# A change to a kernel

A Trainium2 kernel in raw Bass. Each change is traced through the code before it is run; then its result is given, and at the end why.

## The inputs

From the reference program:

~~~python
D_MODEL = 1024
BATCH = 1
SEQ = 256
DEPTH = 1
CHUNK = 64
D_MIX = D_MODEL
ATTN_HEADS = 8
ATTN_KV_HEADS = 2
HEAD_DIM = 64
ATTN_GROUP = ATTN_HEADS // ATTN_KV_HEADS
WINDOW = 128
WIN_CHUNKS = WINDOW // CHUNK
BAND = (WIN_CHUNKS + 1) * CHUNK
D_ATTN = ATTN_HEADS * HEAD_DIM
D_KV = ATTN_KV_HEADS * HEAD_DIM
POOL_WINDOWS = (2, 4, 8, 16)
POOL_GROUPS = len(POOL_WINDOWS)
D_POOL = D_MIX - D_ATTN
POOL_GROUP_DIM = D_POOL // POOL_GROUPS
D_IN = D_ATTN + 2 * D_KV + D_POOL
REL_BUCKETS = 32
REL_MAX_DIST = 128
PEER_KEYS = 128
PEER_EXPERTS = PEER_KEYS * PEER_KEYS
PEER_HEADS = 8
PEER_TOPK = 16
PEER_QDIM = 256
PEER_HALF = PEER_QDIM // 2
PEER_TOKEN_BLOCK = 128
EPS = 1e-6
NEG_INF = -1e30
N_HEADS = 8
HEAD_DIM_2 = D_MODEL // N_HEADS
ATTN_WIDTH = N_HEADS * HEAD_DIM_2
ROT_DIM = HEAD_DIM_2 // 4
ROPE_THETA = 500000.0
MOBA_BLOCK = 256
MOBA_TOPK = 3
Q_CHUNK = 32
LRU_WIDTH = D_MODEL
LRU_BLOCKS = 4
LRU_BLOCK_WIDTH = LRU_WIDTH // LRU_BLOCKS
CONV_WIDTH = 4
LRU_C = 8.0
def setup_inputs(seed=0):
    out = dict(first_inputs(seed))
    for name, value in second_inputs(seed + 1).items():
        if name != "x":
            out[name + "_2"] = value
    return out
def setup_inputs(seed=0):
    import zlib
    import numpy as np
    out = dict(_drawn_inputs(seed))
    spreads = {}
    factors = {'norm1_g': 3.441,
     'q_norm_g': 8.0,
     'k_norm_g': 8.0,
     'attn_sinks': 8.0,
     'pool_scale': 11.863,
     'norm2_g': 56.696,
     'b_rg_a_2': 64.0,
     'b_rg_i_2': 64.0,
     'rel_bias': 3.382,
     'attn_pre_norm_2': 6.232,
     'attn_post_norm_2': 32.027,
     'conv_b_2': 43.223,
     'mlp_pre_norm_2': 28.8,
     'mlp_post_norm_2': 33.855}
    for name, (base, spread) in spreads.items():
        noise = np.random.default_rng([zlib.crc32(name.encode()), seed]).standard_normal(out[name].shape)
        drawn = base * np.exp(spread * noise) if base else spread * noise
        out[name] = jnp.asarray(drawn.astype(out[name].dtype))
    for name, factor in factors.items():
        out[name] = (out[name] * factor).astype(out[name].dtype)
    return out
~~~

## The kernel

This version passes the check below. Parts that the changes do not touch are left out, as marked.

~~~python
import math
from contextlib import ExitStack
import numpy as np
import concourse.bass as bass
from concourse import mybir
F32 = mybir.dt.float32
F32R = mybir.dt.float32r
U32 = mybir.dt.uint32
ALU = mybir.AluOpType
ACT = mybir.ActivationFunctionType
AX = mybir.AxisListType.X
P = 128
SEQ = 256
NT = SEQ // P
D = 1024
NC_ = D // P
# ... lines 17 to 19 left out
HEADS = 8
# ... lines 21 to 27 left out
PH = 8
TOPK = 16
NKEYS = 128
SLOTS = NT * TOPK
# ... lines 32 to 36 left out
AHEAD = 3
QUERIES_FIRST = 2
SLOTS_PER_QUERY = 6
GRING = 8
W_Q, W_KV, W_P, W_OUT, W_PQ = 0, 4, 6, 10, 18
# ... lines 42 to 48 stand in the diff
C_N1, C_PS, C_AP, C_CW, C_CB, C_BA, C_BI, C_LAM, C_MP, C_QG, C_END = 0, 8, 12, 20, 52, 60, 68, 76, 84, 92, 94
def bc(ap, axis, n):
    a = ap.unsqueeze(axis)
    shape = list(a.shape)
    shape[axis] = n
    return a.broadcast_to(shape)
# ... lines 55 to 65 stand in the diff
    ctx = ExitStack()
    with ctx:
        def sb(name, shape, dt=F32):
            return ctx.enter_context(nc.sbuf_tensor(name, shape, dt))
        def sem(name):
            return ctx.enter_context(nc.semaphore(name))
        ps = ctx.enter_context(nc.psum_tensor("ps", [P, 8, 512], F32))
        def banks(b, n=1):
            return ps[:, b:b + n, :].rearrange("p b n -> p (b n)")
        ring = sb("ring", [P, RING, 1024])
        x = sb("x", [P, NT, D])
        xn = sb("xn", [P, NT, D])
# ... lines 78 to 87 left out
        pq_hl = sb("pq_hl", [P, 2, 2, NC_, P], F32R)
        sb("arena2_upper", [P, 2048])
        bias = sb("bias", [P, HEADS, SEQ])
        causal = sb("causal", [P, SEQ])
        prob = sb("prob", [P, 3072])
        row_gain = sb("row_gain", [P, D])
        ident = sb("ident", [P, P])
        cols = sb("cols", [P, C_END])
        sinks = sb("sinks", [P, HEADS])
# ... lines 97 to 102 stand in the diff
        eps_col = sb("eps_col", [P, 1])
        root = sb("root", [P, NT])
        rinv = sb("rinv", [P, NT])
        qk_ss = sb("qk_ss", [P, 2 * 10])
# ... lines 107 to 116 left out
        def view(buf, at, *dims):
# ... lines 118 to 174 left out
        ex = sb("ex", [P, 2, NT, TOPK])
        exs = sb("exs", [P, 2, NT])
        exr = sb("exr", [P, 2, NT])
        gates = sb("gates", [P, 2, SLOTS])
        acts = sb("acts", [P, 2 * SLOTS])
        gel = sb("gel", [P, 2 * SLOTS])
        wts = sb("wts", [P, 2 * SLOTS])
        rel_dram = nc.dram_tensor("rel_scratch", (HEADS, REL_N), F32).ap()
        x_ld = [sem(f"x_ld{t}") for t in range(NT)]
        cols_ld, sinks_ld, pool_ld, row_ld, cst_ld, subk_ld = map(
            sem, ("cols_ld", "sinks_ld", "pool_ld", "row_ld", "cst_ld", "subk_ld"))
        rel_st, bias_ld, out_st = map(sem, ("rel_st", "bias_ld", "out_st"))
        w_ready = [sem(f"w_ready{i}") for i in range(RING)]
        w_used, w_hi, w_lo, rgw_ld = map(sem, ("w_used", "w_hi", "w_lo", "rgw_ld"))
# ... lines 189 to 194 stand in the diff
            sem, ("qksq_done", "v1_done", "qkms", "qkroot", "qkinv_s", "qn_done"))
        rg_done, proj_evac, gated_evac = map(sem, ("rg_done", "proj_evac", "gated_evac"))
        qkT_done, qkT_evac = sem("qkT_done"), sem("qkT_evac")
        pool_mm, q_pool_done, band_mm, pool_evac, pool_lo = map(
            sem, ("pool_mm", "q_pool_done", "band_mm", "pool_evac", "pool_lo"))
        q0_mm, q0_rows, q0_turned, q0_evac = map(sem, ("q0_mm", "q0_rows", "q0_turned", "q0_evac"))
        sc0_done, sc0_evac, half_sq = map(sem, ("sc0_done", "sc0_evac", "half_sq"))
        s_done, s_evac, mx_step, negm_done, exp_done, den_step, p_done = map(
            sem, ("s_done", "s_evac", "mx_step", "negm_done", "exp_done", "den_step", "p_done"))
        pT_done, pT_evac, pv_done, aT_done, aT_lo = map(
            sem, ("pT_done", "pT_evac", "pv_done", "aT_done", "aT_lo"))
        mix_added = sem("mix_added")
        spx, spa = sem("spx"), sem("spa")
        sc_done, sc_evac = sem("sc_done"), sem("sc_evac")
        tk, half_decoded = sem("tk"), sem("half_decoded")
        ex_done, gates_done = sem("ex_done"), sem("gates_done")
        uv_ready = [sem(f"uv_ready{i}") for i in range(GRING)]
        dots_done, gel_done, w_done, diag_made, v_used = map(
            sem, ("dots_done", "gel_done", "w_done", "diag_made", "v_used"))
        x2_done = sem("x2_done")
        v2_act, v2_dve = sem("v2_act"), sem("v2_dve")
        swap_ld = [sem(f"swap_ld{n}") for n in range(2)]
        rope_step, rope_done, g_evac = map(sem, ("rope_step", "rope_done", "g_evac"))
        conv_step, a_done, th_done, lru_step, sqrt_done, hl_done, hid_sq = map(
            sem, ("conv_step", "a_done", "th_done", "lru_step", "sqrt_done", "hl_done", "hid_sq"))
        hl_hi, hl_lo = sem("hl_hi"), sem("hl_lo")
        gt_step, merged_done, sums_done = sem("gt_step"), sem("merged_done"), sem("sums_done")
        post_step, hid_done = map(sem, ("post_step", "hid_done"))
        def tr_banks(k, t):
            return banks(0 if k == 1 else 2 * t, 2)
        def small(k, t):
            at = 448 + 16 * k + 8 * t
            return banks(7)[:, at:at + HEADS]
# ... lines 228 to 230 left out
        def split_pair(n):
            if n in (W_P + 2, W_P + 3):
                return pq_hl[:, n - W_P - 2]
            if n in (W_PQ, W_PQ + 1):
# ... lines 235 to 242 stand in the diff
        def raw(n):
            return ring[:, n % RING, :].rearrange("p (c n) -> p c n", n=P)
        def scores_of(h):
            return sc_all[:, h, :] if h else sc_head0
        def turn_cols(n, count):
            at = n % (2 * SLOTS)
            return slice(at, at + count)
        def uv_slot(n):
            return uv_ring[:, uv_at[n % GRING], :]
        def hold(eng, s, value):
            eng.wait_ge(s, value)
            eng.sem_inc(passed[eng.engine], 1)
        passed = {nc.gpsimd.engine: sem("passed_pool"), nc.vector.engine: sem("passed_dve")}
        block = ctx.enter_context(nc.Block())
        @block.sync
        def _(sp_):
            for t in range(NT):
                sp_.dma_start(x[:, t, :], A["x"][:, t, :]).then_inc(x_ld[t], 16)
            for n in range(RING):
                sp_.dma_start(ring[:, n, :], A["weights"][n]).then_inc(w_ready[n], 16)
            def next_weight(n):
                sp_.wait_ge(w_lo, n - RING + 1)
                sp_.dma_start(ring[:, n % RING, :], A["weights"][n]).then_inc(w_ready[n % RING], 16)
            sp_.dma_start(sinks[:], A["sinks"].broadcast_to([P, HEADS])).then_inc(sinks_ld, 16)
            for n in range(RING, W_X2):
# ... lines 268 to 277 left out
                if n == 10:
                    sp_.dma_start(row_gain[:], A["norm2_g"].broadcast_to([P, D])).then_inc(row_ld, 16)
                if n == 12:
                    sp_.dma_start(subk[:], A["subkeys"]).then_inc(subk_ld, 16)
            last = PH * SLOTS - 1
            sp_.wait_ge(uv_ready[last % GRING], 16 * (last // GRING + 1))
            with sp_.Fori(0, (W_END - W_X2) // RING) as j:
                for s in range(RING):
                    n = W_X2 + s
                    sp_.wait_ge(w_lo, j * RING + (n - RING + 1))
                    sp_.dma_start(ring[:, n % RING, :], A["weights"][j * RING + n]).then_inc(w_ready[n % RING], 16)
        @block.gpsimd
        def _(pool):
# ... lines 291 to 293 left out
            pool.memset(eps_col[:], EPS).then_inc(spare_set, 1)
            pool.iota(iota16[:], [[1, TOPK]], base=0, channel_multiplier=0,
                      allow_small_or_imprecise_dtypes=True).then_inc(const_ready, 1)
            pool.wait_ge(const_ready, 3)
            pool.affine_select(out=ident[:], in_=ident[:], compare_op=ALU.not_equal, fill=1.0, base=0,
# ... lines 299 to 309 stand in the diff
                split_lo(n)
            def gather(h, c):
                n = h * SLOTS + c
                if n >= GRING:
                    pool.wait_ge(v_used, n - GRING + 1)
# ... lines 315 to 317 left out
            for h in range(PH):
                for c in range(SLOTS):
# ... lines 320 to 322 left out
                    elif h == 0 and c == TOPK // 2:
                        pool.wait_ge(tk, topk_at(0, 0) + TOPK_STAGES)
                    elif c == 0 or (h == 0 and c == TOPK):
                        pool.wait_ge(tk, topk_at(h, c // TOPK) + TOPK_STAGES)
                    if h == 0 and c == 1:
                        pool.wait_ge(pv_done, 4)
                    if h == 0 and c == 4:
                        pool.wait_ge(w_used, W_OUT + 2)
                    if h == 0 and c == 6:
                        for n in range(W_PQ + QUERIES_FIRST, SPLIT_LATE):
                            split_lo(n)
                        pool.wait_ge(w_used, W_OUT + 8)
                    gather(h, c)
                    late = (h * SLOTS + c - GRING) / SLOTS_PER_QUERY
                    if late in range(W_X2 - SPLIT_LATE):
# ... lines 338 to 346 stand in the diff
            act.dma_start(onehot[:], A["onehot"]).then_inc(cst_ld, 16)
            act.dma_start(rel_sb[:], A["rel_bias"]).then_inc(cst_ld, 16)
            def square_sum(t, src):
                act.activation(xn[:, t, :], src, ACT.Square, accum_out=ssq[:, t:t + 1]).then_inc(sq_done, 1)
            def load_table(func):
                act.activation(root_spare[:], root_spare[:], func)
            def load_root_table():
# ... lines 354 to 363 stand in the diff
                act.wait_ge(w_ready[n % RING], at(16 * (n // RING + 1), step // RING * 16))
                if n >= SPLIT and n not in OWN_HOME:
                    act.wait_ge(w_used, at(PRIOR.get(n, n - SPLIT) + 1, step))
                act.activation(split_pair(n)[:, 0], raw(n), ACT.Identity).then_inc(w_hi, 1)
            def evac_xT(k, t, gain, chunks=range(NC_)):
                for c in chunks:
                    if c % 4 == 0:
                        act.wait_ge(tr_done, 4 * k + 2 * t + c // 4 + 1)
                    i = act.activation(xT[:, 0, c, t * P:(t + 1) * P],
                                       tr_banks(k, t)[:, c * P:(c + 1) * P], ACT.Identity,
                                       scale=1.0 if gain is None else cols[:, gain + c:gain + c + 1])
                    if c % 4 == 3:
                        i.then_inc(xT_act, 1)
            def evac_proj(f, dst, func=ACT.Identity, bias=0.0):
                return act.activation(dst, banks(f % 2)[:, 0:SEQ], func, bias=bias)
# ... lines 379 to 392 left out
            for t in range(NT):
                act.activation(qk_sq[:, t, 0:512], banks(4 + t), ACT.Square).then_inc(qksq_done, 1)
                act.activation(qk_sq[:, t, 512:640], banks(6 + t)[:, 0:P], ACT.Square).then_inc(qksq_done, 1)
# ... lines 396 to 401 left out
            act.activation(qk_root[:], qk_ss[:], ACT.Sqrt, bias=eps_col[:], scale=1.0 / HD).then_inc(qkroot, 1)
# ... lines 403 to 408 left out
            act.activation(qT[:, 0].rearrange("p a b -> p (a b)"), banks(2), ACT.Identity,
                           scale=cols[:, C_QG:C_QG + 1]).then_inc(qkT_evac, 1)
            act.wait_ge(qkT_done, 2)
            act.activation(kT[:], banks(3)[:, 0:SEQ], ACT.Identity,
                           scale=cols[:, C_QG + 1:C_QG + 2]).then_inc(qkT_evac, 1)
# ... lines 414 to 417 left out
            act.activation(qT[:, 1].rearrange("p a b -> p (a b)"), banks(4), ACT.Identity,
                           scale=cols[:, C_QG:C_QG + 1]).then_inc(qkT_evac, 1)
# ... lines 420 to 424 left out
            def exponentials(b, t, midway=None):
                act.wait_ge(negm_done, 2 * b + t + 1)
                for h in range(HEADS):
# ... lines 428 to 430 left out
                    i = act.activation(to, prob_view(t)[:, h, :], ACT.Exp,
                                       bias=negm[:, t, h:h + 1], accum_out=den[:, t, h:h + 1])
# ... lines 433 to 439 left out
            def heads_out(t, kv):
                n = 2 * t + kv
                act.wait_ge(pv_done, n + 1)
                src = banks(n).rearrange("p (c r n) -> p c r n", c=2, r=2)
# ... lines 444 to 451 left out
            def pooled_out(t):
                act.wait_ge(band_mm, t + 1)
                for g in range(4):
                    act.activation(yT[:, 0, 4 + g, t * P:(t + 1) * P], banks(1 if t else 6)[:, g * P:(g + 1) * P], ACT.Identity,
                                   scale=cols[:, C_PS + g:C_PS + g + 1]).then_inc(pool_evac, 1)
# ... lines 457 to 469 left out
            def mix_square(t):
                act.wait_ge(mix_added, 2 * t + 1)
                act.activation(xn[:, t, 0:512], x[:, t, 0:512], ACT.Square,
                               accum_out=half_ssq[:, t:t + 1]).then_inc(half_sq, 1)
                act.wait_ge(half_sq, 2 * t + 1)
                act.activation(half_eps[:, t:t + 1], half_ssq[:, t:t + 1], ACT.Identity, bias=eps_col[:],
                               scale=1.0 / D).then_inc(half_sq, 1)
                act.wait_ge(mix_added, 2 * t + 2)
                act.activation(xn[:, t, 512:D], x[:, t, 512:D], ACT.Square,
                               accum_out=ssq[:, t:t + 1]).then_inc(sq_done, 1)
# ... lines 480 to 484 left out
            def query(m):
                act.wait_ge(w_used, W_PQ + m + 1)
                act.activation(qpT[:, m // 2 % 2, m % 2, :], banks((F_PQ + m) % 2)[:, 0:SEQ],
                               ACT.Identity).then_inc(proj_evac, 1)
            def first_queries(t):
                if t == 0:
                    act.wait_ge(q0_mm, 1)
                else:
                    act.wait_ge(w_used, W_PQ + 2)
# ... lines 494 to 499 left out
            def scores_out(hh):
                act.wait_ge(sc_done, hh)
                act.activation(sc_all[:, hh, :], banks(6 + hh % 2), ACT.Identity).then_inc(sc_evac, 1)
            def gate_exps(h, tiles=range(NT)):
                act.wait_ge(tk, topk_at(h, tiles[0]) + 9)
                if h >= 2:
                    act.wait_ge(gates_done, h)
                for t in tiles:
# ... lines 508 to 515 stand in the diff
                act.wait_ge(w_done, turn)
                for m in range(n, n + count):
                    if m >= GRING:
                        act.wait_ge(v_used, m - GRING + 1)
                    act.activation(diag[:, m % GRING, :], ident[:], ACT.Identity,
                                   scale=wts[:, turn_cols(m, 1)]).then_inc(diag_made, 1)
            def pair_weights(h, p):
                n = h * SLOTS + 2 * p
                if n == PH * SLOTS - 2:
                    weights(n, 1, n // 2 + 1)
                    weights(n + 1, 1, n // 2 + 2)
                else:
                    weights(n, 2, n // 2 + 1)
# ... lines 529 to 543 left out
            for h in range(PH):
                for p in range(SLOTS // 2):
# ... lines 546 to 554 left out
                    late, step = divmod(h * SLOTS + 2 * p - SLOTS_PER_QUERY, SLOTS_PER_QUERY)
# ... lines 556 to 565 left out
                    if h == PH - 1 and p == 0:
                        act.wait_ge(tk, topk_at(PH - 1, 0) + TOPK_STAGES)
# ... lines 568 to 583 left out
            for m in range(8):
                split_hi(W_X2 + m + AHEAD)
                act.wait_ge(w_used, W_X2 + m + 1)
                act.activation(xc[:, m, :], banks((F_X2 + m) % 2)[:, 0:SEQ], ACT.Identity,
                               scale=cols[:, C_CW + 24 + m:C_CW + 25 + m],
                               bias=cols[:, C_CB + m:C_CB + m + 1]).then_inc(proj_evac, 1)
# ... lines 590 to 616 left out
            for c in range(8):
                act.activation(a_buf[:, c, :], Rg[:, c, :], ACT.Exp, scale=s8[:, c:c + 1]).then_inc(a_done, 1)
                if c % 4 == 3:
                    split_hi(W_G2 + AHEAD + 1 + c // 4)
            for c in range(8):
                act.wait_ge(a_done, c + 1)
                act.activation(Rg[:, c, :], Rg[:, c, :], ACT.Tanh, scale=s8n[:, c:c + 1]).then_inc(th_done, 1)
# ... lines 624 to 647 left out
            act.activation(Rg[:].rearrange("p a b -> p (a b)"), Rg[:].rearrange("p a b -> p (a b)"),
                           ACT.Sqrt).then_inc(sqrt_done, 1)
            for n, b in enumerate((2, 3, 6, 7)):
                act.wait_ge(pv_done, 4 + n + 1)
                act.activation(yT[:, 0, 2 * n:2 * n + 2, :].rearrange("p a b -> p (a b)"), banks(b),
                               ACT.Identity).then_inc(aT_done, 1)
            gate_evacs(8)
            split_hi(W_BA + AHEAD)
            act.wait_ge(hl_done, 1)
            act.wait_ge(w_used, W_GATES + 16)
# ... lines 658 to 685 stand in the diff
                for m in range(16):
                    if not isinstance(i, int):
                        split_hi(W_MLP + m + AHEAD, i, 16)
                    elif W_MLP + 16 * i + m + AHEAD < W_END:
                        split_hi(W_MLP + 16 * i + m + AHEAD)
                    if m < 8:
                        act.wait_ge(w_used, i * 16 + (W_MLP + m + 1))
                        act.activation(hid[:, m, :], banks((F_UP + m) % 2)[:, 0:SEQ], ACT.Relu).then_inc(proj_evac, 1)
            with act.Fori(0, 3) as i:
                mlp_turn(i)
# ... lines 696 to 706 stand in the diff
                dve.wait_ge(root_done, norm_at(r, t) + 1)
                dve.reciprocal(rinv[:, t:t + 1], root[:, t:t + 1]).then_inc(inv_done, 1)
                dve.wait_ge(inv_done, norm_at(r, t) + 1)
            def normalised(t, src=None, with_gain=False):
                if with_gain:
                    for half in range(2):
                        at = slice(half * 512, (half + 1) * 512)
                        dve.scalar_tensor_tensor(out=xn[:, t, at], in0=x[:, t, at], scalar=rinv[:, t:t + 1],
                                                 in1=row_gain[:, at], op0=ALU.mult, op1=ALU.mult).then_inc(xn_done, 1)
# ... lines 716 to 721 stand in the diff
                for c in chunks:
                    if c % 4 == 0:
                        dve.wait_ge(xT_act, 4 * k + 2 * t + c // 4 + 1)
                    src = tr_banks(k, t)[:, c * P:(c + 1) * P]
                    i = dve.scalar_tensor_tensor(out=xT[:, 1, c, t * P:(t + 1) * P], in0=src,
                                                 scalar=1.0 if gain is None else cols[:, gain + c:gain + c + 1],
                                                 in1=xT[:, 0, c, t * P:(t + 1) * P].bitcast(F32),
                                                 op0=ALU.mult, op1=ALU.subtract)
                    if c % 4 == 3:
                        i.then_inc(xT_dve, 1)
            lam = cols[:, C_LAM:C_LAM + 8]
            dve.wait_ge(cols_ld, 16)
            dve.tensor_scalar(sp[:, 2, :], lam, -1.0, None, ALU.mult).then_inc(spx, 1)
# ... lines 735 to 739 left out
            dve.tensor_tensor_reduce(xn[:, 1, :], x[:, 1, :], x[:, 1, :], 1.0, 0.0, ALU.mult, ALU.add,
                                     ssq[:, 1:2]).then_inc(sq_done, 1)
# ... lines 742 to 770 left out
            dve.memset(bias[CHUNK:P, :, 3 * CHUNK:], NEG).then_inc(const_ready, 1)
# ... lines 772 to 777 left out
            def q_scaled(t):
                for kv in range(KV):
                    dve.tensor_tensor(qn[:, t, 0:4, kv * HD:(kv + 1) * HD],
                                      banks(4 + t)[:, kv * 256:(kv + 1) * 256].rearrange("p (j d) -> p j d", d=HD),
                                      bc(qk_inv[:, t, 4 * kv:4 * kv + 4], 2, HD), ALU.mult).then_inc(qn_done, 1)
# ... lines 783 to 818 left out
            def probabilities(b, t, part=slice(0, HEADS)):
                src = prob_view(t)
                if b == 0 and t == 0:
                    src = banks(5, 2).rearrange("p (h k) -> p h k", k=P)
# ... lines 823 to 832 left out
            def pooled_lo(t):
                dve.wait_ge(pool_evac, 4 * t + 4)
                for g in range(4):
                    at = slice(t * P, (t + 1) * P)
# ... lines 837 to 839 left out
            def heads_lo(t, kv):
                n = 2 * t + kv
                dve.wait_ge(aT_done, n + 1)
                src = banks(n).rearrange("p (c r n) -> p c r n", c=2, r=2)
                for r in range(2):
                    rows = slice(r * HD, (r + 1) * HD)
                    at = (slice(2 * kv, 2 * kv + 2), slice(t * P, (t + 1) * P))
# ... lines 847 to 849 left out
            def mix_add(t, half):
# ... lines 851 to 854 left out
                at = slice(half * 512, (half + 1) * 512)
# ... lines 856 to 948 left out
            def first_eight():
                small = cand2[:, 0, 0:half * half]
                pair = slice(0, 2)
                def step(k, i):
# ... lines 953 to 982 left out
            def make_gates(h, tiles=(0, 1)):
# ... lines 984 to 988 left out
                dve.tensor_tensor(gates[:, h % 2, :].rearrange("p (t k) -> p t k", t=NT)[:, ts], ex[:, h % 2, ts],
                                  bc(exr[:, h % 2, ts], 2, TOPK), ALU.mult).then_inc(gates_done, 1)
# ... lines 991 to 1005 left out
            def weights(h, c, count, turn):
                n = h * SLOTS + c
                dve.wait_ge(gates_done, gates_at(h, c // TOPK))
                dve.wait_ge(gel_done, turn)
                dve.tensor_tensor(wts[:, turn_cols(n, count)], gates[:, h % 2, c:c + count], gel[:, turn_cols(n, count)],
                                  ALU.mult).then_inc(w_done, 1)
# ... lines 1012 to 1032 left out
            evac_xT(1, 1, None)
            make_gates(0, (0,))
            for h in range(PH):
                for p in range(SLOTS // 2):
# ... lines 1037 to 1039 left out
                    if h == PH - 1 and p == 11:
                        rstd(2, 0)
                        normalised(0, banks(2, 2))
                        keep_sums(0)
                    if h == PH - 1 and p in (13, 14):
                        evac_xT(2, 0, C_AP, range(4 * (p - 13), 4 * (p - 12)))
                    if h == 4 and p == 12:
                        softplus()
# ... lines 1048 to 1054 stand in the diff
                for back in (1, 2, 3):
                    if back == 1:
                        dve.wait_ge(proj_evac, F_X2 + m + 1)
                    else:
                        dve.wait_ge(conv_step, 3 * m + back - 1)
                    dve.scalar_tensor_tensor(out=xc[:, m, back:], in0=banks((F_X2 + m) % 2)[:, 0:SEQ - back],
                                             scalar=cols[:, C_CW + 8 * (3 - back) + m:C_CW + 8 * (3 - back) + m + 1],
                                             in1=xc[:, m, back:], op0=ALU.mult, op1=ALU.add).then_inc(conv_step, 1)
            dve.wait_ge(cst_ld, 64)
            for n in range(2):
                rows = projT[0:ROT, 8 * n:8 * n + 8, :]
                dve.wait_ge(swap_ld[n], 32)
                dve.tensor_tensor(swapped[n], swapped[n], bc(rope_sin, 1, 8), ALU.mult).then_inc(rope_step, 1)
                dve.tensor_tensor(rows, rows, bc(rope_cos, 1, 8), ALU.mult).then_inc(rope_step, 1)
                dve.wait_ge(rope_step, 2 * n + 2)
                dve.tensor_tensor(rows, rows, swapped[n], ALU.add).then_inc(rope_done, 1)
# ... lines 1071 to 1090 left out
            dve.tensor_tensor(a_sq, a_buf, a_buf, ALU.mult).then_inc(lru_step, 1)
            dve.wait_ge(lru_step, 1)
            dve.wait_ge(th_done, 8)
            dve.scalar_tensor_tensor(out=Rg.rearrange("p a b -> p (a b)"), in0=a_sq.rearrange("p a b -> p (a b)"), scalar=1.0,
                                     in1=Rg.rearrange("p a b -> p (a b)"), op0=ALU.add, op1=ALU.mult).then_inc(lru_step, 1)
            dve.tensor_tensor(Ig[:], Ig[:], xc[:], ALU.mult).then_inc(lru_step, 1)
            dve.wait_ge(lru_step, 3)
            dve.wait_ge(sqrt_done, 1)
            dve.tensor_tensor(Ig[:], Ig[:], Rg[:], ALU.mult).then_inc(lru_step, 1)
            dve.wait_ge(lru_step, 4)
            for c in range(8):
                dve.tensor_tensor_scan(xc[:, c, :], a_buf[:, c, :], Ig[:, c, :], 0.0, ALU.mult,
                                       ALU.add).then_inc(lru_step, 1)
            dve.wait_ge(lru_step, 12)
            dve.wait_ge(proj_evac, F_G2 + 8)
            dve.tensor_tensor(xc[:], xc[:], projT[:, 24:32, :], ALU.mult).then_inc(hl_done, 1)
            for n, b in enumerate((2, 3, 6, 7)):
                dve.wait_ge(aT_done, 4 + n + 1)
                c = slice(2 * n, 2 * n + 2)
                split_lo(yT, c, banks(b).rearrange("p (a b) -> p a b", a=2)).then_inc(aT_lo, 1)
            for m in range(8):
                dve.wait_ge(w_used, W_BA + m + 1)
                dve.tensor_tensor(projT[:, 32 + m, :], banks((F_BA + m) % 2)[:, 0:SEQ], projT[:, 32 + m, :],
                                  ALU.mult).then_inc(gated_evac, 1)
                dve.wait_ge(hl_hi, m + 1)
                split_lo(xT, m, xc[:, m, :]).then_inc(hl_lo, 1)
            for m in range(8):
                dve.wait_ge(w_used, W_BL + m + 1)
                both = banks((F_BL + m) % 2)[:, 0:SEQ]
                dve.tensor_tensor(both, both, projT[:, 40 + m, :], ALU.mult).then_inc(gated_evac, 1)
                dve.wait_ge(gated_evac, 8 + m + 1)
                dve.tensor_tensor(both, both, projT[:, 32 + m, :], ALU.add).then_inc(merged_done, 1)
                dve.wait_ge(merged_done, 3 * m + 1)
# ... lines 1124 to 1144 stand in the diff
                    dve.wait_ge(proj_evac, i * 8 + (F_BA + m + 1))
                    dve.tensor_tensor(hid[:, m, :], hid[:, m, :], hid[:, m, :], ALU.mult).then_inc(hid_sq, 1)
                    dve.wait_ge(hid_sq, i * 16 + (2 * m + 1))
                    dve.tensor_copy(yT[:, 0, m, :], hid[:, m, :]).then_inc(hid_sq, 1)
                    dve.wait_ge(hid_sq, i * 16 + (2 * m + 2))
# ... lines 1150 to 1156 stand in the diff
                for c in range(NC_):
                    if c % 4 == 0:
                        pe.wait_ge(xn_done, xn_at(k, t, c // 4))
                    i = pe.transpose(tr_banks(k, t)[:, c * P:(c + 1) * P],
                                     xn[:, t, c * P:(c + 1) * P], ident[:])
                    if c % 4 == 3:
                        i.then_inc(tr_done, 1)
            def weight(n, turn=None):
                pe.wait_ge(w_lo, n + 1 if turn is None else turn * 8 + (n + 1))
                return split_pair(n)
            def matmul3(dst, lhs, rhs, start, stop):
                pe.matmul(dst, lhs[0], rhs[0], start=start, stop=False)
                pe.matmul(dst, lhs[0], rhs[1], start=False, stop=False)
                return pe.matmul(dst, lhs[1], rhs[0], start=False, stop=stop)
# ... lines 1171 to 1180 left out
            def fresh_xTc(k):
                def chunk(c):
# ... lines 1183 to 1186 left out
            yTc = lambda c: parts(yT, c, slice(None))
            evacuated = lambda f, turn=None: (lambda: pe.wait_ge(
                proj_evac, f - 1 if turn is None else turn * 8 + (f - 1)))
            def row_half(w, lhs, t, half, first, last):
                return matmul3(banks(4 + 2 * t + half).rearrange("p (c n) -> p c n", n=P), lhs,
                               parts(w, slice(4 * half, 4 * half + 4)), first, last)
            def row_product(n, lhs, first, last):
                w = weight(n)
                for t in range(NT):
                    for half in range(2):
                        i = row_half(w, lhs(t), t, half, first, last)
                i.then_inc(w_used, 1)
            def half_rows(w_at, lhs, t, last, first=False):
                w = weight(w_at)
                for half in range(2):
# ... lines 1202 to 1214 stand in the diff
            for t in range(NT):
                transposes(0, t)
            for n in range(4):
                w = weight(W_Q + n)
                for t in range(NT):
                    if n % 2 == 0:
                        pe.wait_ge(xT_dve, 2 * t + n // 2 + 1)
                    for cc in range(2):
                        c = 2 * n + cc
                        i = matmul3(banks(4 + t).rearrange("p (c n) -> p c n", n=P),
                                    parts(xT, c, slice(t * P, (t + 1) * P)),
                                    parts(w, slice(4 * cc, 4 * cc + 4)), c == 0, c == 7)
# ... lines 1227 to 1399 left out
            for h in range(PH):
                for c in range(SLOTS):
                    n, t = h * SLOTS + c, c // TOPK
                    pe.wait_ge(diag_made, n + 1)
                    for half in range(2):
# ... lines 1405 to 1410 stand in the diff
                    if n == 3:
                        for m in range(QUERIES_FIRST, QUERIES_FIRST + 2):
                            key_scores(m)
                    late, step = divmod(n - SLOTS_PER_QUERY, SLOTS_PER_QUERY)
                    m = QUERIES_FIRST + 2 + late
                    if late >= 0 and step == 1 and m <= 2 * PH:
                        if late:
                            key_scores(m - 1)
                        if m < 2 * PH:
                            query_product(m)
                    if n == PH * SLOTS - 7:
# ... lines 1422 to 1434 left out
            for kind in range(2):
                for m in range(8):
# ... lines 1437 to 1440 left out
                    for ic in range(2):
                        at = (g % 2 * 4 + ic * 2 + jc) * P
# ... lines 1443 to 1470 left out
            for n, b in enumerate((2, 3, 6, 7)):
                for h in (2 * n, 2 * n + 1):
                    for t in range(NT):
                        at = h % 2 * SEQ + t * P
                        for kt in range(t + 1):
                            g = GROUPS.index((t, kt, h // 4))
                            i = pe.matmul(banks(b)[:, at:at + P], v2[:, kt, h * P:(h + 1) * P],
# ... lines 1478 to 1482 left out
            for m in range(8):
                product(F_BA + m, W_BA + m, yTc,
# ... lines 1485 to 1487 left out
                return xTc(c)
            for m in range(8):
                product(F_BL + m, W_BL + m, xTc if m else fresh_hl,
                        (lambda: pe.wait_ge(merged_done, 3 * (m - 1))) if m >= 2 else (lambda: pe.wait_ge(gated_evac, 8)))
# ... lines 1492 to 1500 stand in the diff
            for i in range(4):
                for m in range(8):
                    turn = W_MLP + 16 * i
                    product(F_UP + m, turn + m, fresh_xTc(3) if i == 0 and m == 0 else xTc,
                            lambda: pe.wait_ge(proj_evac, 8 * i + F_UP + m - 17))
                for m in range(8 if i < 3 else 4):
                    w = weight(turn + 8 + m)
                    pe.wait_ge(hid_done, 8 * i + m + 1)
                    for t in range(NT):
                        for half in range(2):
# ... lines 1511 to 1519 stand in the diff
    n = np.abs(rel)
    large = 8 + (np.log(np.maximum(n, 1).astype(np.float32) / np.float32(8)) / np.float32(math.log(16))
                 * np.float32(8)).astype(np.int32)
    return np.where(rel > 0, 16, 0) + np.where(n < 8, n, np.minimum(large, 15))
# ... lines 1524 to 1526 left out
def kernel(**inputs):
# ... lines 1528 to 1563 left out
    at, to = np.arange(SEQ)[:, None], np.arange(SEQ)[None]
# ... lines 1565 to 1595 left out
~~~

## The check

Each version is built for the chip and then run in the instruction-level simulator with its race detector on. The run must end, and the outputs must be finite and agree with the reference within bounds. A version can fail by a data race, a semaphore race, a deadlock, NaN or inf, wrong values, a read of memory that it has not written, or a refusal by the build. The simulator fills memory that was never written with NaN and refuses most reads of bytes that still belong to an earlier tile. The race detector takes semaphore waits and drains, with what follows from them, as order. Queue order serves between TensorE's matmuls and transposes, except in the row-tile case below; on another engine it does not order a compute instruction's write after an earlier compute instruction's read, whatever the distance. It also counts as data races, when nothing orders them, two engines on one PSUM bank and 32-partition quadrant, reads included; two matmuls from different row tiles of one tiling mode into one bank and quadrant; and two Pool instructions in which different Q7 cores both read or both write the same 16 partitions, the cores being counted from each operand's start partition. A wait on an engine's compute instruction covers its earlier compute instructions. Most reads of SBUF or PSUM bytes last written under another tensor's name are refused, padding included.

## Change 1, to the kernel above

~~~diff
--- before.py
+++ after.py
@@ -42,7 +42,7 @@
 W_X2, W_QK2, W_G2, W_V2, W_GATES = 34, 42, 58, 66, 74
 SPLIT_LATE = W_PQ + QUERIES_FIRST + 2
 PRIOR = {13: 5, 14: 6, 15: 7, 16: 4, 17: 9, 18: 8, 19: 9, 20: 12, 21: 13, 22: 14, 23: 15, 24: 16}
-OWN_HOME = (8, 9, 10, 11, 12)
+OWN_HOME = (8, 9, 10, 11, 12, 114, 115)
 W_BA, W_BL, W_OUT2, W_MLP, W_END = 90, 98, 106, 114, 178
 F_P, F_PQ, F_X2, F_QK2, F_RG, F_G2, F_GATES = 0, 2, 18, 26, 42, 58, 66
 F_BA, F_BL, F_UP = 82, 90, 98
@@ -55,11 +55,17 @@
 def topk_at(h, t):
     return (t if h == 0 else h + 1) * TOPK_STAGES
 def xn_at(k, t, half=1):
-    if k == 1:
-        return 2 + 2 * t + half + 1
-    return t + 1 if k == 0 else 2 * k + t + 3
+    if k == 0:
+        return t + 1
+    if k == 2:
+        return 7 if t == 0 else 8 + half
+    return (2 if k == 1 else 9) + 2 * t + half + 1
 def p_at(b, t, hh=0):
     return 4 + t if b else 1 if t == 0 else 2 + hh
+HALVES = [slice(0, 512), slice(512, 1024)]
+PARTS = [(2, 1), (3, 0), (3, 1), (4, 0), (4, 1), (5, 0), (5, 1)]
+def part_at(r, t):
+    return 2 * PARTS.index((r, t))
 def norm_at(r, t):
     return 6 + 2 * t + (r - 3) if r in (3, 4) else 2 * r + t
 def build(nc, A, out):
@@ -97,6 +103,8 @@
         rel_sb = sb("rel_sb", [32, HEADS])
         iota16 = sb("iota16", [P, TOPK])
         ssq = sb("ssq", [P, NT])
+        part_ssq = sb("part_ssq", [P, NT])
+        part_eps = sb("part_eps", [P, NT])
         half_ssq = sb("half_ssq", [P, NT])
         half_eps = sb("half_eps", [P, NT])
         root_spare = sb("root_spare", [P, 1])
@@ -189,6 +197,7 @@
         const_ready = sem("const_ready")
         spare_set = sem("spare_set")
         sq_done, root_done, inv_done = map(sem, ("sq_done", "root_done", "inv_done"))
+        part_sq, gained_done, first_half_done = map(sem, ("part_sq", "gained_done", "first_half_done"))
         xn_done, tr_done, xT_act, xT_dve = map(sem, ("xn_done", "tr_done", "xT_act", "xT_dve"))
         rel_mm, rel_cp = sem("rel_mm"), sem("rel_cp")
         qksq_done, v1_done, qkms, qkroot, qkinv_s, qn_done = map(
@@ -235,8 +244,10 @@
                 return pq_hl[:, n - W_PQ]
             if n in (W_OUT, W_OUT + 1):
                 return late_hl[:, n - W_OUT]
-            if n in (W_OUT + 2, W_PQ + 2):
+            if n in (W_OUT + 2, W_PQ + 2) or n >= W_MLP and (n - W_MLP) % 16 == 0:
                 return extra_hl
+            if n >= W_MLP and (n - W_MLP) % 16 == 1:
+                return pq_hl[:, 0]
             if n == W_OUT + 7:
                 return xT[:, :, :, P:SEQ]
             return w_hl[:, n % SPLIT]
@@ -299,11 +310,11 @@
                                pattern=[[-1, P]], channel_multiplier=1).then_inc(const_ready, 1)
             pool.affine_select(out=causal[:], in_=causal[:], compare_op=ALU.is_ge, fill=NEG, base=P,
                                pattern=[[-1, SEQ]], channel_multiplier=1).then_inc(const_ready, 1)
-            def split_lo(n, i=None):
+            def split_lo(n, i=None, step=8):
                 if i is None:
                     pool.wait_ge(w_hi, n + 1)
                 else:
-                    hold(pool, w_hi, i * 8 + (n + 1))
+                    hold(pool, w_hi, i * step + (n + 1))
                 pair = split_pair(n)
                 pool.tensor_tensor(pair[:, 1], raw(n), pair[:, 0].bitcast(F32), ALU.subtract).then_inc(w_lo, 1)
             for n in range(W_PQ + QUERIES_FIRST):
@@ -338,9 +349,12 @@
                         split_lo(SPLIT_LATE + int(late))
             for n in range(W_X2, W_X2 + 8):
                 split_lo(n)
-            with pool.Fori(0, (W_END - W_X2) // 8 - 1) as i:
+            with pool.Fori(0, (W_MLP - W_X2) // 8 - 1) as i:
                 for n in range(W_X2 + 8, W_X2 + 16):
                     split_lo(n, i)
+            with pool.Fori(0, (W_END - W_MLP) // 16) as i:
+                for n in range(W_MLP, W_MLP + 16):
+                    split_lo(n, i, 16)
         @block.scalar
         def _(act):
             act.dma_start(cols[:], A["cols"]).then_inc(cols_ld, 16)
@@ -354,10 +368,22 @@
                 load_table(ACT.Sqrt)
             def square_root(r, t):
                 act.wait_ge(sq_done, norm_at(r, t) + 1)
+                eps = eps_col[:]
                 if r == 1:
                     act.wait_ge(half_sq, 2 * t + 2)
-                act.activation(root[:, t:t + 1], ssq[:, t:t + 1], ACT.Sqrt,
-                               bias=half_eps[:, t:t + 1] if r == 1 else eps_col[:], scale=1.0 / D).then_inc(root_done, 1)
+                    eps = half_eps[:, t:t + 1]
+                if (r, t) in PARTS:
+                    act.wait_ge(part_sq, part_at(r, t) + 2)
+                    eps = part_eps[:, t:t + 1]
+                act.activation(root[:, t:t + 1], ssq[:, t:t + 1], ACT.Sqrt, bias=eps,
+                               scale=1.0 / D).then_inc(root_done, 1)
+            def first_half_square(r, t, src):
+                act.activation(xn[:, t, 0:512], src, ACT.Square, accum_out=part_ssq[:, t:t + 1]).then_inc(part_sq, 1)
+                act.wait_ge(part_sq, part_at(r, t) + 1)
+                act.activation(part_eps[:, t:t + 1], part_ssq[:, t:t + 1], ACT.Identity, bias=eps_col[:],
+                               scale=1.0 / D).then_inc(part_sq, 1)
+            def second_half_square(t, src):
+                act.activation(xn[:, t, 512:D], src, ACT.Square, accum_out=ssq[:, t:t + 1]).then_inc(sq_done, 1)
             def split_hi(n, i=None, step=8):
                 def at(value, scale):
                     return value if i is None else i * scale + value
@@ -508,8 +534,14 @@
                     act.activation(ex[:, h % 2, t, :], best[:, t, :], ACT.Exp, bias=nbest[:, t:t + 1],
                                    accum_out=exs[:, h % 2, t:t + 1]).then_inc(ex_done, 1)
             def x2_square(t):
-                act.wait_ge(v_used, PH * SLOTS - (NT - 1 - t) * TOPK)
-                act.activation(xn[:, t, :], banks(2 + 2 * t, 2), ACT.Square, accum_out=ssq[:, t:t + 1]).then_inc(sq_done, 1)
+                if t == 0:
+                    act.wait_ge(v_used, PH * SLOTS - TOPK)
+                    act.activation(xn[:, 0, :], banks(2, 2), ACT.Square, accum_out=ssq[:, 0:1]).then_inc(sq_done, 1)
+                else:
+                    act.wait_ge(first_half_done, 1)
+                    first_half_square(2, 1, banks(4))
+                    act.wait_ge(v_used, PH * SLOTS)
+                    second_half_square(1, banks(5))
             def weights(n, count, turn):
                 act.wait_ge(dots_done, n + count)
                 act.activation(gel[:, turn_cols(n, count)], acts[:, turn_cols(n, count)], ACT.Gelu).then_inc(gel_done, 1)
@@ -658,28 +690,34 @@
             for m in range(8):
                 act.activation(xT[:, 0, m, :], xc[:, m, :], ACT.Identity).then_inc(hl_hi, 1)
                 split_hi(W_BA + AHEAD + 1 + m)
-            for n in range(W_BA + AHEAD + 9, W_OUT2 + 8):
+            for n in range(W_BA + AHEAD + 9, W_MLP + 2):
                 split_hi(n)
             load_root_table()
-            def sums_square(n, t, last):
+            def first_sums(n, t):
+                act.wait_ge(sums_done, 3 + 3 * n + 2 * t + 1)
+                first_half_square(3 + 2 * n, t, banks(4 + 2 * t))
+            def second_sums(n, t, last):
                 if t == 0:
-                    act.wait_ge(sums_done, n + 4)
+                    act.wait_ge(sums_done, 3 + 3 * n + 2)
                 else:
                     act.wait_ge(w_used, last)
-                square_sum(t, banks(4 + 2 * t, 2))
+                second_half_square(t, banks(5 + 2 * t))
                 square_root(3 + 2 * n, t)
             def new_x_square(t):
+                act.wait_ge(post_step, 2 * t + 1)
+                first_half_square(4, t, x[:, t, 0:512])
                 act.wait_ge(post_step, 2 * t + 2)
-                act.activation(xn[:, t, :], x[:, t, :], ACT.Square, accum_out=ssq[:, t:t + 1]).then_inc(sq_done, 1)
+                second_half_square(t, x[:, t, 512:D])
                 square_root(4, t)
-            sums_square(0, 0, W_OUT2 + 8)
-            split_hi(W_MLP)
+            first_sums(0, 0)
+            second_sums(0, 0, W_OUT2 + 8)
+            first_sums(0, 1)
             new_x_square(0)
-            sums_square(0, 1, W_OUT2 + 8)
-            evac_xT(3, 0, C_MP)
+            second_sums(0, 1, W_OUT2 + 8)
+            evac_xT(3, 0, C_MP, range(4))
             new_x_square(1)
             act.dma_start(row_gain[:], A["mlp_post"].broadcast_to([P, D])).then_inc(row_ld, 16)
-            split_hi(W_MLP + 1)
+            evac_xT(3, 0, C_MP, range(4, 8))
             evac_xT(3, 1, C_MP)
             split_hi(W_MLP + 2)
             def mlp_turn(i):
@@ -696,11 +734,13 @@
             mlp_turn(3)
             load_root_table()
             for t in range(NT):
-                sums_square(1, t, W_END)
+                first_sums(1, t)
+                second_sums(1, t, W_END)
             for t in range(NT):
-                act.wait_ge(post_step, 4 + 2 * t + 2)
-                act.dma_start(out[t], x[:, t, :]).then_inc(out_st, 16)
-            act.wait_ge(out_st, 16 * NT)
+                for half in range(2):
+                    act.wait_ge(post_step, 4 + 2 * t + half + 1)
+                    act.dma_start(out[t][:, HALVES[half]], x[:, t, HALVES[half]]).then_inc(out_st, 16)
+            act.wait_ge(out_st, 16 * NT * 2)
         @block.vector
         def _(dve):
             def rstd(r, t):
@@ -716,6 +756,9 @@
                 else:
                     dve.tensor_scalar(xn[:, t, :], x[:, t, :] if src is None else src, rinv[:, t:t + 1], None,
                                       ALU.mult).then_inc(xn_done, 1)
+            def normalised_halves(t, src):
+                for at in HALVES:
+                    dve.tensor_scalar(xn[:, t, at], src[:, at], rinv[:, t:t + 1], None, ALU.mult).then_inc(xn_done, 1)
             def split_lo(pair, c, src):
                 return dve.tensor_tensor(pair[:, 1, c, :], src, pair[:, 0, c, :].bitcast(F32), ALU.subtract)
             def evac_xT(k, t, gain, chunks=range(NC_)):
@@ -1048,7 +1091,7 @@
                 if h < PH - 1:
                     make_gates(h + 1)
             rstd(2, 1)
-            normalised(1, banks(4, 2))
+            normalised_halves(1, banks(4, 2))
             evac_xT(2, 1, C_AP)
             keep_sums(1)
             for m in range(8):
@@ -1124,21 +1167,32 @@
                 dve.tensor_copy(yT[:, 0, m, :], both).then_inc(merged_done, 1)
                 dve.wait_ge(merged_done, 3 * m + 2)
                 split_lo(yT, m, both).then_inc(merged_done, 1)
-            def post_norm(r, n, t):
+            def gained(r, n, t, half):
+                if half == 0:
+                    dve.wait_ge(part_sq, part_at(r, t) + 1)
+                else:
+                    dve.wait_ge(sq_done, norm_at(r, t) + 1)
+                sums = banks(4 + 2 * t + half)
+                dve.tensor_tensor(sums, sums, row_gain[:, HALVES[half]], ALU.mult).then_inc(gained_done, 1)
+            def new_x(r, n, t):
                 rstd(r, t)
-                sums = banks(4 + 2 * t, 2)
-                dve.scalar_tensor_tensor(out=sums, in0=sums, scalar=rinv[:, t:t + 1],
-                                         in1=row_gain[:], op0=ALU.mult, op1=ALU.mult).then_inc(post_step, 1)
-                dve.wait_ge(post_step, 4 * n + 2 * t + 1)
-                dve.tensor_tensor(x[:, t, :], x[:, t, :], sums, ALU.add).then_inc(post_step, 1)
+                dve.wait_ge(gained_done, 4 * n + 2 * t + 2)
+                for half, at in enumerate(HALVES):
+                    dve.scalar_tensor_tensor(out=x[:, t, at], in0=banks(4 + 2 * t + half), scalar=rinv[:, t:t + 1],
+                                             in1=x[:, t, at], op0=ALU.mult, op1=ALU.add).then_inc(post_step, 1)
             dve.wait_ge(row_ld, 32)
-            post_norm(3, 0, 0)
+            for half in range(2):
+                gained(3, 0, 0, half)
+            new_x(3, 0, 0)
+            gained(3, 0, 1, 0)
             rstd(4, 0)
-            normalised(0)
-            post_norm(3, 0, 1)
-            evac_xT(3, 0, C_MP)
+            normalised_halves(0, x[:, 0, :])
+            gained(3, 0, 1, 1)
+            new_x(3, 0, 1)
+            evac_xT(3, 0, C_MP, range(4))
             rstd(4, 1)
-            normalised(1)
+            normalised_halves(1, x[:, 1, :])
+            evac_xT(3, 0, C_MP, range(4, 8))
             evac_xT(3, 1, C_MP)
             with dve.Fori(0, 4) as i:
                 for m in range(8):
@@ -1150,7 +1204,9 @@
                     split_lo(yT, m, hid[:, m, :]).then_inc(hid_done, 1)
             dve.wait_ge(row_ld, 48)
             for t in range(NT):
-                post_norm(5, 1, t)
+                for half in range(2):
+                    gained(5, 1, t, half)
+                new_x(5, 1, t)
         @block.tensor
         def _(pe):
             def transposes(k, t):
@@ -1202,13 +1258,19 @@
                     i = row_half(w, lhs, t, half, first, last)
                 return i
             def row_products_by_tile(weights, lhs, ready):
-                for t in range(NT):
+                for n, (w_at, chunk) in enumerate(weights):
+                    ready(chunk)
+                    w = weight(w_at)
+                    for half in range(2):
+                        i = row_half(w, lhs(chunk, 0), 0, half, False, n == len(weights) - 1)
+                        if n == len(weights) - 1:
+                            i.then_inc(sums_done, 1)
+                for half in range(2):
                     for n, (w_at, chunk) in enumerate(weights):
-                        ready(chunk, t)
-                        i = half_rows(w_at, lhs(chunk, t), t, n == len(weights) - 1)
-                        if t == 1:
+                        i = row_half(weight(w_at), lhs(chunk, 1), 1, half, False, n == len(weights) - 1)
+                        if half == 1:
                             i.then_inc(w_used, 1)
-                    if t == 0:
+                    if half == 0:
                         i.then_inc(sums_done, 1)
             rows_of_yT = lambda c, t: parts(yT, c, slice(t * P, (t + 1) * P))
             pe.wait_ge(const_ready, 5)
@@ -1405,6 +1467,8 @@
                         j = pe.matmul(banks(2 + 2 * t + half), diag[:, n % GRING, :],
                                       uv_slot(n)[:, D + half * 512:D + (half + 1) * 512],
                                       start=False, stop=(h == PH - 1 and c % TOPK == TOPK - 1))
+                        if n == PH * SLOTS - 1 and half == 0:
+                            j.then_inc(first_half_done, 1)
                     j.then_inc(v_used, 1)
                     if n == 1:
                         query_product(QUERIES_FIRST + 1)
@@ -1492,9 +1556,8 @@
             for c in range(4):
                 pe.wait_ge(merged_done, 3 * c + 3)
                 row_product(W_OUT2 + c, lambda t: parts(yT, c, slice(t * P, (t + 1) * P)), c == 0, False)
-            def merged(c, t):
-                if t == 0:
-                    pe.wait_ge(merged_done, 3 * c + 3)
+            def merged(c):
+                pe.wait_ge(merged_done, 3 * c + 3)
             row_products_by_tile([(W_OUT2 + c, c) for c in range(4, 8)], rows_of_yT, merged)
             for t in range(NT):
                 transposes(3, t)
@@ -1511,9 +1574,8 @@
                             j = row_half(w, parts(yT, m, slice(t * P, (t + 1) * P)), t, half,
                                          i == 0 and m == 0, False)
                     j.then_inc(w_used, 1)
-            def hidden(m, t):
-                if t == 0:
-                    pe.wait_ge(hid_done, 8 * 3 + m + 1)
+            def hidden(m):
+                pe.wait_ge(hid_done, 8 * 3 + m + 1)
             row_products_by_tile([(W_END - 8 + m, m) for m in range(4, 8)], rows_of_yT, hidden)
 def t5_buckets():
     rel = REL_LO + np.arange(REL_N)
~~~

### Trace

1. The diff, hunk by hunk.
 - `OWN_HOME` gains 114 and 115. `xn_at` is renumbered for k=2 and k=3. `HALVES`, `PARTS` and `part_at` are new.
 - `part_ssq` and `part_eps` ([P,2] each) and semaphores `part_sq`, `gained_done`, `first_half_done` are new.
 - `split_pair` sends 114+16j to `extra_hl` and 115+16j to `pq_hl[:, 0]`.
 - Pool `split_lo` gets a step, and its loop is cut at W_MLP.
 - ACT gets half squares, new `sums_done` values, earlier splits of 114 and 115, split evacuations and half output DMAs.
 - DVE gets `normalised_halves`, `gained` and `new_x`, in banks 4 to 7.
 - PE gets a reordered `row_products_by_tile`, and `first_half_done` on turn 255.

2. Do the Pool loops still cover every weight? The first has (114-34)//8-1 = 9 trips over 42..49, which is 42 to 113. The second has 64//16 = 4 trips over 114..129, which is 114 to 177. Waits are `i * step + (n + 1)`: 115 at first, 146 for n=129 with i=1, 178 at the end. Homes repeat every 16 by `(n - W_MLP) % 16`, so a static address serves all trips. The ring index already repeated every 8.

3. Can a new home be overwritten early? In the ACT loop n runs 117..132, with 130 and 131 going to the new homes. Neither is in `OWN_HOME`, so `w_used` must reach 131-SPLIT+16i. The previous tenant 114+16i needs 115+16i, which is met for SPLIT up to 16. The SPLIT line is left out. The other slots are only reused later than before. The static splits of turn 3 are 165..177, with no new home among them.

4. Weights 114 and 115 carry no `w_used` wait. `extra_hl` last held weight 20 and `pq_hl[:, 0]` weight 18 under weight names. ACT splits 113 first, which waits for `w_used` at 114-SPLIT, far beyond both. Whether second-layer views lie over these buffers is in lines 118 to 174, left out. On the printed lines nothing reads them then.

5. `xn_done` counts: k=0 gives 1, 2; k=1 gives 3..6; `normalised(0)` for k=2 gives 7; `normalised_halves(1)` gives 8, 9; k=3 gives 10, 11, 12, 13. `xn_at(2,1,half)` = 8+half and `xn_at(3,t,half)` = 10+2t+half. Each transpose group of four waits for its own half. They agree.

6. Is bank 4 finished at `first_half_done`? Turn 255 has t=1 and half 0, so bank 2+2+0 = 4, and half 1 goes to bank 5. The increment sits on the bank-4 matmul, and the Trainium skill's TensorE page says matmuls complete in program order. ACT reads bank 4 while PE writes bank 5, so there is no bank conflict. Its scratch `xn[:, 1, 0:512]` was last needed by the dots, which precede the gelu, weights and diagonal of turn 255. The second half waits `v_used` 256.

7. `part_sq` order on ACT is (2,1), (3,0), (3,1), (4,0), (4,1), (5,0), (5,1), exactly `PARTS`. So (3,0) takes 3, 4; (3,1) takes 5, 6; (5,1) takes 13, 14. `sq_done` order remains (3,0)=7, (4,0)=8, (3,1)=9, (4,1)=10, matching `norm_at`+1.

8. Reuse of `part_ssq` and `part_eps`: `square_root` waits `part_at + 2`, covering the read of `part_ssq` before its next write. `part_eps[0]` is rewritten for (4,0) after `post_step` 1, which follows DVE's wait on root (3,0). (4,1) follows `post_step` 3 in the same way. (3,1) follows `sums_done` 6, long after root (2,1) fed DVE and then PE. The accumulated halves are written before they are read, and the bias sums to total/D+eps.

9. `sums_done`: the printed old wait `n + 4` implies 3 earlier increments. Each call now adds three. Call 0 gives 4 (bank 4), 5 (bank 5) and 6 (bank 6). ACT waits 3+0+1, 3+2 and 3+2+1. Call 1 gives 7, 8, 9 against the same formula with n=1. Bank 7 is gated by `w_used` 114 or 178.

10. Does the reordered product keep the accumulation whole? All four t=0 chunks come first, then t=1 half 0, then half 1 with `w_used`. For `W_OUT2` the bank starts stay in the earlier `row_product` with c == 0. Weights 110..113 must all be split before `w_used` passes 110. Weight 113 needs 114-SPLIT, at most 110 for SPLIT of 4 or more, and the old order already needed this. 114 and 115 wait for nothing there. No cycle forms.

11. `gained` on banks: (3,0) half 0 waits `part_sq` 3, when ACT's read of bank 4 is over. Half 1 waits `sq_done` 7 for bank 5. (3,1) half 0 waits 5 for bank 6, while PE may be in bank 7. Half 1 waits 9. `tensor_tensor` takes one PSUM input plus `row_gain`, fp32, which is legal. `gained_done` waits are 2, 4, 6, 8 against counts of two per tile; the third `gained`, issued early, is covered by 4. `new_x` has one PSUM and one SBUF tensor.

12. Could ACT and DVE block each other? ACT issues first_sums(0,1) before `new_x_square(0)`. DVE issues `new_x(3,0,0)`, then gained(3,0,1,0) needing `part_sq` 5, then rstd(4,0). ACT needs `post_step` 1 and 2, both already issued. Second_sums(0,1) needs only PE. ACT then evacuates chunks 0..3 of (3,0), whose xn halves 10 and 11 are issued. DVE does new_x(3,0,1) before its own evacuation, feeding ACT's `post_step` 3 and 4. Chunks 4..7 follow on both. It advances.

13. Overwrites on DVE: rstd(4,0) rewrites `rinv[0]` after root (4,0), which ACT made after `post_step` 2, so the reads by `new_x` are covered. `row_gain` is reloaded after ACT's `post_step` 4, later than every first-round `gained`. PE writes banks 4 to 7 again only after `hid_done`, later still on DVE. The second-round x writes follow long chains through PE.

14. Output: `post_step` is 4 after round one, and ACT waits 5, 6, 7, 8 for the four halves. Four DMAs of 16 make 64 = 16*NT*2, waited for only in full.

15. Forecast: counts, banks and orders agree throughout. The riskiest new access is the early split of 115 into `pq_hl[:, 0]`. The `w_used` wait of weight 113 closes it as far as printed lines reach, and only a left-out view could upset it. A pass is expected.

Verdict before the run: it passes the check (chance of passing: 82 in 100).

### Result

The version passed the check. It also gave the right result on a Trainium2 chip.

## Why change 1 passed

A near version deadlocked:

~~~text
DeadlockException: Deadlock detected!
simulate(): machine quiescent with 49 timeline(s) still parked — deadlock:
  core 0 I-10622: parked on SemWait { wait: SyncWait { sync_type: semaphore, id: 117, ant_name: Some("w_lo"), wait_mode: sem_ge_reg, wait_value: None, wait_reg: Some("SP_tmp_155") }, receive_overhead_ns: 0 }
  core 0 I-1372: parked on SemWait { wait: SyncWait { sync_type: semaphore, id: 116, ant_name: Some("w_hi"), wait_mode: sem_ge_reg, wait_value: None, wait_reg: Some("Pool_tmp_1369") }, receive_overhead_ns: 8 }
[cut]
~~~

From that version to this one:

~~~diff
--- before.py
+++ after.py
@@ -64,5 +64,5 @@
     return 4 + t if b else 1 if t == 0 else 2 + hh
 HALVES = [slice(0, 512), slice(512, 1024)]
-PARTS = [(2, 1), (3, 0), (4, 0), (3, 1), (4, 1), (5, 0), (5, 1)]
+PARTS = [(2, 1), (3, 0), (3, 1), (4, 0), (4, 1), (5, 0), (5, 1)]
 def part_at(r, t):
     return 2 * PARTS.index((r, t))
~~~

A place that breaks easily is the fixed order of the `part_sq` counts. `first_half_square` raises `part_sq` with its square and at once waits `part_at(r, t) + 1` on its own queue, so `PARTS` must list the pairs exactly as ACT issues them. ACT issues `first_sums(0, 0)`, `second_sums(0, 0, W_OUT2 + 8)`, `first_sums(0, 1)`, then `new_x_square(0)`. The passing list has (3, 1) third and (4, 0) fourth. After (2, 1) and (3, 0) the count is 4, the square of (3, 1) makes it 5, and the wait is 4 + 1 = 5.

The near version swaps those two entries. `part_at(3, 1)` becomes 6, so ACT waits for 7 at a count of 5. Only ACT raises `part_sq`, and its next increments stand behind that wait.

The message is cut, and its printed part does not show the `part_sq` wait. It shows a Pool register wait on `w_hi` and an SP register wait on `w_lo`. These are likely the consequence: ACT makes no further `split_hi`, Pool gets no `w_hi`, and SP gets no `w_lo`. The rule comes from the code: a wait on the queue that alone raises the semaphore must ask for no more than that queue has already issued.

The trace in hindsight. The forecast was right. Step 7 decided it by matching the ACT order to `PARTS`: 5 and 6 for (3, 1), 13 and 14 for (5, 1). Step 12 then followed ACT and DVE through the interleaving, where `gained(3, 0, 1, 0)` needs `part_sq` 5.



Step 3 rested on the unprinted `SPLIT`, step 4 on unseen views over `extra_hl` and `pq_hl`, and step 6 on dot-product lines left out. The result settles, for this kernel, that the early splits of 114 and 115 break nothing the check sees. Step 15 named that split as the riskiest access; the near version shows that the order in `PARTS` was at least as fragile.

To carry over. When a table turns names into counts of one semaphore and the issuing order of the work is changed, list the engine's calls in program order and compare each count with each wait, first of all waits on the queue that raises it.
